# A change to a kernel

A Trainium2 kernel in raw Bass. Each change is traced through the code before it is run; then its result is given, and at the end why.

## The inputs

From the reference program:

~~~python
D_MODEL = 1024
BATCH = 1
SEQ = 256
DEPTH = 2
A_WIDTH = D_MODEL // 2
A_HEAD_DIM = 128
A_HEADS = A_WIDTH // A_HEAD_DIM
A_CHUNK = 64
B_WIDTH = D_MODEL - A_WIDTH
B_HEAD_DIM = 64
B_HEADS = B_WIDTH // B_HEAD_DIM
B_CONFIGS = ((128, 1), (512, 4), (2048, 16))
EVEN_IN = 5 * A_WIDTH + 3 * B_WIDTH
C_HEADS = 8
C_HEAD_DIM = D_MODEL // C_HEADS // 2
C_Q_BLOCK = 128
ODD_IN = 3 * D_MODEL
D_FF = 2816
N_EXPERTS = 8
TOP_K = 2
ROPE_THETA = 10000.0
LN_EPS = 1e-5
RMS_EPS = 1e-5
MASK_VALUE = -1e30
MIN_FORGET = 1e-30
DEEPNORM_ALPHA = (2 * DEPTH) ** 0.25
DEEPNORM_BETA = (8 * DEPTH) ** -0.25
N_EVEN = (DEPTH + 1) // 2
N_ODD = DEPTH // 2
F32 = jnp.float32
kernel_name = 'hybrid_hgrn2_dilated_diffattn_moe_encoder'
_drawn_inputs = setup_inputs
def setup_inputs(seed: int = 0) -> dict:
    key = jax.random.key(seed)
    keys = iter(jax.random.split(key, 32))
    D = D_MODEL
    beta = DEEPNORM_BETA
    def normal(shape, scale):
        return jax.random.normal(next(keys), shape, F32) * scale
    def gain(shape):
        return 1.0 + normal(shape, 0.02)
    even_cols = jnp.concatenate([jnp.ones((3 * A_WIDTH,), F32), jnp.full((A_WIDTH,), beta, F32),
                                 jnp.ones((A_WIDTH + 2 * B_WIDTH,), F32), jnp.full((B_WIDTH,), beta, F32)])
    odd_cols = jnp.concatenate([jnp.ones((2 * D,), F32), jnp.full((D,), beta, F32)])
    return {
        'x': normal((BATCH, SEQ, D), 1.0),
        'ev_w_in': normal((N_EVEN, D, EVEN_IN), D ** -0.5) * even_cols,
        'ev_lb_logits': normal((N_EVEN, A_WIDTH), 0.5),
        'ev_hgrn_norm': gain((N_EVEN, A_HEAD_DIM)),
        'ev_w_out': normal((N_EVEN, D, D), beta * D ** -0.5),
        'ev_ln1_g': gain((N_EVEN, D)),
        'ev_ln1_b': normal((N_EVEN, D), 0.02),
        'ev_w1': normal((N_EVEN, D, D_FF), beta * D ** -0.5),
        'ev_w3': normal((N_EVEN, D, D_FF), beta * D ** -0.5),
        'ev_w2': normal((N_EVEN, D_FF, D), beta * D_FF ** -0.5),
        'ev_ln2_g': gain((N_EVEN, D)),
        'ev_ln2_b': normal((N_EVEN, D), 0.02),
        'od_w_in': normal((N_ODD, D, ODD_IN), D ** -0.5) * odd_cols,
        'od_lambda': normal((N_ODD, 4, C_HEAD_DIM), 0.1),
        'od_subln': gain((N_ODD, 2 * C_HEAD_DIM)),
        'od_w_out': normal((N_ODD, D, D), beta * D ** -0.5),
        'od_ln1_g': gain((N_ODD, D)),
        'od_ln1_b': normal((N_ODD, D), 0.02),
        'od_router': normal((N_ODD, D, N_EXPERTS), D ** -0.5),
        'od_w1': normal((N_ODD, N_EXPERTS, D, D_FF), beta * D ** -0.5),
        'od_w3': normal((N_ODD, N_EXPERTS, D, D_FF), beta * D ** -0.5),
        'od_w2': normal((N_ODD, N_EXPERTS, D_FF, D), beta * D_FF ** -0.5),
        'od_ln2_g': gain((N_ODD, D)),
        'od_ln2_b': normal((N_ODD, D), 0.02),
    }
def setup_inputs(seed=0):
    import zlib
    import numpy as np
    out = dict(_drawn_inputs(seed))
    spreads = {}
    factors = {'ev_hgrn_norm': 8.0,
     'ev_ln2_g': 2.701,
     'od_lambda': 8.0,
     'od_subln': 37.427,
     'od_ln1_g': 7.564,
     'od_ln1_b': 16.445,
     'od_ln2_g': 22.649,
     'od_ln2_b': 23.264,
     'ev_ln2_b': 2.831}
    for name, (base, spread) in spreads.items():
        noise = np.random.default_rng([zlib.crc32(name.encode()), seed]).standard_normal(out[name].shape)
        drawn = base * np.exp(spread * noise) if base else spread * noise
        out[name] = __import__('jax').numpy.asarray(drawn.astype(out[name].dtype))
    for name, factor in factors.items():
        out[name] = (out[name] * factor).astype(out[name].dtype)
    return out
~~~

## The kernel

This version passes the check below. Parts that the changes do not touch are left out, as marked.

~~~python
import math
from contextlib import ExitStack
import numpy as np
import concourse.bass as bass
from concourse import mybir
ALU = mybir.AluOpType
ACT = mybir.ActivationFunctionType
AX_X = mybir.AxisListType.X
F32 = mybir.dt.float32
F32R = mybir.dt.float32r
U8 = mybir.dt.uint8
I32 = mybir.dt.int32
P = 128
S, D = 256, 1024
NT = S // P
KD = D // P
AH, AD = 4, 128
BH, BD = 8, 64
CH, CD = 8, 64
FF = 2816
KF = FF // P
NE = 8
EVEN_IN, ODD_IN = 4096, 3072
# ... lines 24 to 32 left out
NB = 512
NU = 352
UB = FF // NU
TILE = 1536
GT = 4
RAW = 2 * GT
G_SQ = [(2, NB)] * GT
G_UP = [(4, NU)] * GT
# ... lines 41 to 73 left out
    before = np.broadcast_to((e[None, :] < e[:, None]).astype(np.float32).reshape(1, -1), (P, NE * NE))
# ... lines 75 to 81 left out
def trunk(nc, a, c, out):
    with ExitStack() as ctx:
        sem = lambda name: ctx.enter_context(nc.semaphore(name))
# ... lines 85 to 100 left out
        xT_hi = own("xT_hi", [P, KD, S], F32R)
        xT_lo = own("xT_lo", [P, KD, S], F32R)
        small = own("small", [P, 3, P])
        ident, earlier, slots = small[:, 0, :], small[:, 1, :], small[:, 2, :]
        rope = own("rope", [P, NT, 2, BD // 2])
        stat = own("stat", [P, NT, 2, 6])
# ... lines 107 to 110 left out
        before = own("before", [P, NE, NE])
        vec = own("vec", [P, 96])
# ... lines 113 to 120 left out
        proj, o = at("proj", [P, NT, EVEN_IN], F32, o)
        levraw = nc.alloc_sbuf_tensor_at("levraw", [P, (2 * LEV_SLOTS + NL - 1) * P], F32, offset=o)
        sA, oA = at("sA", [P, NT, 1024], F32, o)
# ... lines 124 to 126 left out
        hT, oC = at("hgT", [P, 3, AH, S], F32, oB)
# ... lines 128 to 138 left out
        proj2, d1 = at("proj2", [P, NT, ODD_IN], F32, after_gains)
# ... lines 140 to 144 left out
        sub, d5 = at("sub", [P, 2 * CD], F32, d4)
        lamv, d6 = at("lamv", [P, 4, CD], F32, d5)
        sq2 = proj2[:, :, D:D + 512].rearrange("p t (h c) -> p t h c", h=4)
        on2 = proj2[:, :, D + 512:2 * D].rearrange("p t (h c) -> p t h c", h=4)
# ... lines 149 to 162 left out
        xT_f, m14 = at("xT_f", [P, KD, S], F32, m5)
# ... lines 164 to 170 left out
        psum = ctx.enter_context(nc.psum_tensor("psum", [P, 8, 512], F32))
# ... lines 172 to 176 left out
        t_ps, t_hi, t_lo = sem("t_ps"), sem("t_hi"), sem("t_lo")
        in_act, in_dve = sem("in_act"), sem("in_dve")
        ln_mv, ln_rstd = sem("ln_mv"), sem("ln_rstd")
        ln_done, mix_done = sem("ln_done"), sem("mix_done")
        up_silu, up_h = sem("up_silu"), sem("up_h")
        ht_ps, ht_hi, ht_lo = sem("ht_ps"), sem("ht_hi"), sem("ht_lo")
        g_sig, g_k, g_f, g_ln, g_hi, g_lo, g_lev = (sem(n) for n in ("g_sig", "g_k", "g_f", "g_ln", "g_hi", "g_lo", "g_lev"))
# ... lines 184 to 188 left out
        ht2_ps, ht2_act, ht2_dve = sem("ht2_ps"), sem("ht2_act"), sem("ht2_dve")
        e_ps, e_exp, e_qk, s_ps, s_ev, o_ps = (sem(n) for n in ("e_ps", "e_exp", "e_qk", "s_ps", "s_ev", "o_ps"))
        r_sq, r_ms, r_rs, r_out = (sem(n) for n in ("r_sq", "r_ms", "r_rs", "r_out"))
# ... lines 192 to 194 left out
        rt_in, bf_in, rx_act, rx_dve, m_lg, m_sel, m_ex, m_d, m_pos, more_set, xn_set = (
            sem(n) for n in ("rt_in", "bf_in", "rx_act", "rx_dve", "m_lg", "m_sel", "m_ex", "m_d", "m_pos", "more_set", "xn_set"))
        m_pick, m_ga, m_ga_hi, m_ga_lo, m_put_r, m_gt, m_cur = (
            sem(n) for n in ("m_pick", "m_ga", "m_ga_hi", "m_ga_lo", "m_put_r", "m_gt", "m_cur"))
        m_silu, m_h, m_tp, m_thi, m_tlo, m_yhi, m_ylo, m_sc, m_acc = (
            sem(n) for n in ("m_silu", "m_h", "m_tp", "m_thi", "m_tlo", "m_yhi", "m_ylo", "m_sc", "m_acc"))
        on_kept, heads_out = sem("on_kept"), sem("heads_out")
        ones_set, sub_in, lm_in, lam_s = sem("ones_set"), sem("sub_in"), sem("lm_in"), sem("lam_s")
        rows_done, out_sent = sem("rows_done"), sem("out_sent")
        def by_bank(xT, b):
            return xT[:, 4 * (b % 2):4 * (b % 2) + 4, (b // 2) * P:(b // 2 + 1) * P]
        def rawv(par, j, kc, n):
            return raw[GT * par + j][:, 0:kc * n].rearrange("p (k n) -> p k n", n=n)
        def load_group(sp, q, par, shapes, srcs, first=False):
            for j, ((kc, n), src) in enumerate(zip(shapes, srcs)):
                if not first:
                    sp.wait_ge(lo_done, 2 * GT * q + GT * (par - 2) + j + 1)
                sp.dma_start(rawv(par, j, kc, n), src).then_inc(raw_full[GT * par + j], 16)
        def split_hi(act, q, par, shapes, first=False):
            for j, (kc, n) in enumerate(shapes):
# ... lines 215 to 217 left out
                nc.scalar.copy(whi[j][:, 0:kc * n], raw[GT * par + j][:, 0:kc * n]).then_inc(hi_done, 1)
        def split_lo(dve, q, par, shapes, js=range(GT)):
            for j in js:
                kc, n = shapes[j]
                dve.wait_ge(hi_done, 2 * GT * q + GT * par + j + 1)
                nc.vector.tensor_tensor(wlo[j][:, 0:kc * n], raw[GT * par + j][:, 0:kc * n],
                                        whi[j][:, 0:kc * n].bitcast(F32), ALU.subtract).then_inc(lo_done, 1)
        def group_used(q, par):
            return 2 * GT * q + GT * (par + 1)
        def tile_products(pe, q, par, j, kc, n, k0, lhs, outs, first_k, last_k):
            pe.wait_ge(lo_done, 2 * GT * q + GT * par + j + 1)
            hi, lo = lhs
            for kk in range(kc):
# ... lines 231 to 233 left out
                for ps, t0 in outs:
                    nc.tensor.matmul(ps, hi[:, k, t0:t0 + P], w_h, start=(k == first_k), stop=False)
                    nc.tensor.matmul(ps, hi[:, k, t0:t0 + P], w_l, start=False, stop=False)
                    last = nc.tensor.matmul(ps, lo[:, k, t0:t0 + P], w_h, start=False, stop=(k == last_k))
            last.then_inc(tile_used, 1)
        Q_IN, Q_OUT, Q_UP, Q_DN, Q_IN2, Q_OUT2, Q_MOE = 0, 4, 5, 9, 11, 14, 15
# ... lines 240 to 268 left out
        def q_moe(n):
            return Q_MOE + 6 * n
# ... lines 271 to 316 left out
        def _(pool):
            n_link = [0]
            def link(ins):
                n_link[0] += 1
                ins.then_inc(pool_link, 1)
                pool.wait_ge(pool_link, n_link[0])
# ... lines 323 to 327 left out
            def rsqrt(dst, src, scale):
                link(nc.gpsimd.tensor_scalar(dst, src, scale, EPS, ALU.mult, ALU.add))
                return nc.gpsimd.tensor_tensor(dst, dst, neg_half[:, 0:dst.shape[1]], ALU.pow)
            def ln_rsqrt(i):
                for t in range(NT):
                    pool.wait_ge(ln_mv, NT * i + t + 1)
                    rsqrt(ln_rs[:, t:t + 1], mv[:, t, 1:2], 1.0).then_inc(ln_rstd, 1)
            def rotate(src, t, tmp, done):
# ... lines 336 to 346 left out
                nc.gpsimd.tensor_tensor(half[:, :, 0, :], Ah[:, :, 0, :], Bh[:, :, 1, :], ALU.subtract).then_inc(done, 1)
                nc.gpsimd.tensor_tensor(half[:, :, 1, :], Ah[:, :, 1, :], Bh[:, :, 0, :], ALU.add).then_inc(done, 1)
# ... lines 349 to 359 left out
            for t in range(NT):
# ... lines 361 to 363 left out
                nc.gpsimd.tensor_tensor(v, v, hnorm[:, None, :].broadcast_to([P, AH, AD]), ALU.mult).then_inc(gate_c, 1)
            pool.wait_ge(g_k, 1)
            pool.wait_ge(g_f, 1)
            pool.wait_ge(in_act, 7)
            pool.wait_ge(in_dve, 7)
            for u, (t, col) in enumerate((t, col) for t in range(NT) for col in (QB, KB)):
                if u:
                    pool.wait_ge(rope_done, 2 * u)
                rotate(proj[:, t, col:col + 512], t, ropeT, rope_done)
            def rms_heads(r, on, gain, dst):
                pool.wait_ge(r_ms, r + 1)
                link(rsqrt(vec[:, 40:48], vec[:, 32:40], 1.0 / AD))
                rs = vec[:, 40:48].rearrange("p (t h) -> p t h", h=4)[:, :, :, None].broadcast_to([P, NT, 4, 128])
                link(nc.gpsimd.tensor_tensor(on, on, rs, ALU.mult))
                nc.gpsimd.tensor_tensor(dst.rearrange("p t (h c) -> p t h c", h=4), on, gain, ALU.mult).then_inc(heads_out, 1)
            rms_heads(0, on0, proj[:, :, GA:GA + 512].rearrange("p t (h c) -> p t h c", h=4), proj[:, :, 0:512])
# ... lines 380 to 384 left out
            pool.dma_start(sub[:], a["od_subln"][0].partition_broadcast(P)).then_inc(sub_in, 16)
# ... lines 386 to 388 left out
            for u, (col, t) in enumerate((col, t) for col in (0, D) for t in range(NT)):
                if t == 0:
                    pool.wait_ge(in_act, 10 + 2 * col // D)
                    pool.wait_ge(in_dve, 10 + 2 * col // D)
                if u:
# ... lines 394 to 401 stand in the diff
            load_gains(3, "od_ln2_g", "od_ln2_b")
            ln_rsqrt(3)
        @block.scalar
        def _(act):
            def transposed_hi(i):
                for b in range(4):
                    act.wait_ge(t_ps, 4 * i + b + 1)
                    nc.scalar.copy(by_bank(xT_hi, b), psum[:, 4 + b, :].rearrange("p (k s) -> p k s", s=P)).then_inc(t_hi, 1)
            def keep_square(sq, on, ready, value):
                act.wait_ge(ready, value)
                nc.scalar.copy(on, psum[:, 6:8, :].rearrange("p t (h c) -> p t h c", h=4)).then_inc(on_kept, 1)
                act.wait_ge(on_kept, 1 if on is on0 else 2)
                nc.scalar.activation(sq, on, ACT.Square).then_inc(r_sq, 1)
            transposed_hi(0)
            split_hi(act, Q_IN, 0, G_SQ, first=True)
            act.wait_ge(lb_d, 1)
            nc.scalar.activation(lbs[:, 0, :], lbs[:, 0, :], ACT.Exp).then_inc(lb_e, 1)
            def in_block(q, par, dst, col, after):
                after()
                act.wait_ge(tile_used, group_used(q, par))
                nc.scalar.copy(dst[:, 0, bass.ds(col, NB)], psum[:, 2 * par, :]).then_inc(in_act, 1)
            def even_block(b):
                q, par = Q_IN + b // 2, b % 2
                nxt = (q, 1) if par == 0 else (q + 1, 0)
                in_block(q, par, proj, b * NB, lambda: split_hi(act, *nxt, G_SQ))
            for b in range(3):
                even_block(b)
            act.wait_ge(in_dve, 3)
            act.wait_ge(in_act, 3)
            act.wait_ge(g_lev, 2)
            nc.scalar.activation(sB[:], proj[:, :, ZF:ZF + 1024], ACT.Sigmoid, scale=-1.0).then_inc(g_sig, 1)
            nc.scalar.activation(sA[:], proj[:, :, ZF:ZF + 1024], ACT.Sigmoid).then_inc(g_sig, 1)
            even_block(3)
            even_block(4)
            act.wait_ge(in_dve, 5)
            act.wait_ge(in_act, 5)
            nc.scalar.activation(sga[:], proj[:, :, GA:GA + 512], ACT.Sigmoid).then_inc(g_sig, 1)
            act.wait_ge(g_f, 1)
# ... lines 440 to 454 stand in the diff
                                     psum[:, 0:4, :].rearrange("p b (d l c) -> p b d l c", d=2, l=2)[:, :, :, n % 2, :],
                                     ACT.Exp).then_inc(e_exp, 1)
            for b in (0, 2):
                act.wait_ge(bt_ps, b + 1)
                nc.scalar.copy(qkT[:, 2 * b:2 * b + 2, :].rearrange("p k s -> p (k s)"), psum[:, b, :]).then_inc(bt_act, 1)
            keep_square(sq0, on0, o_ps, 1)
            def move_probs(h):
# ... lines 462 to 464 left out
                nc.scalar.copy(pT[h % 2][:].rearrange("p s t -> p (s t)"), psum[:, 4 + h % 2, :]).then_inc(b_te, 1)
            for h in range(BH):
                act.wait_ge(b_nm, h + 1)
                for t in range(NT):
                    nc.scalar.activation(zP[h % 2][:, t, :], zP[h % 2][:, t, :], ACT.Exp,
                                         bias=vec[:, 16 + 2 * h + t:17 + 2 * h + t],
                                         accum_out=vec[:, 48 + 2 * h + t:49 + 2 * h + t]).then_inc(b_p, 1)
# ... lines 472 to 490 left out
            def hidden_hi(g):
                act.wait_ge(ht_ps, g + 1)
                nc.scalar.copy(hT_hi[:, 2 * g:2 * g + 2, :].rearrange("p k s -> p (k s)"), psum[:, g % 4, :]).then_inc(ht_hi, 1)
# ... lines 494 to 509 left out
            def queries_keys(half):
                for b in (0, 2):
                    act.wait_ge(bt_ps, 4 + 4 * half + b + 1)
                    k0 = 8 * half + 2 * b
                    nc.scalar.copy(qkT2[:, k0:k0 + 2, :].rearrange("p k s -> p (k s)"), psum[:, 4 + b, :]).then_inc(bt_act, 1)
# ... lines 515 to 519 left out
            nc.scalar.activation(vec[:, 90:92], vec[:, 88:90], ACT.Exp).then_inc(lam_x, 1)
            def map_exps(h):
# ... lines 522 to 525 left out
                for u in range(4):
                    nc.scalar.activation(eP[p][:, u // 2, u % 2, :], psum[:, 2 * p + u // 2, (u % 2) * S:(u % 2 + 1) * S],
                                         ACT.Exp, bias=vec[:, 16 + 4 * p + u:17 + 4 * p + u], scale=CD ** -0.5,
                                         accum_out=vec[:, 48 + 4 * p + u:49 + 4 * p + u]).then_inc(c_e, 1)
            def move_maps(h):
# ... lines 531 to 533 left out
                nc.scalar.copy(aT[h % 2][:].rearrange("p s t -> p (s t)"), psum[:, 4 + h % 2, :]).then_inc(c_te, 1)
            map_exps(0)
            map_exps(1)
            for h in range(CH):
                move_maps(h)
                if h + 2 < CH:
                    map_exps(h + 2)
# ... lines 541 to 551 stand in the diff
            act.wait_ge(m_d, 1)
            nc.scalar.activation(route[:, 4], route[:, 3], ACT.Exp).then_inc(m_ex, 1)
            def gather_hi(n):
                for b in range(2):
                    act.wait_ge(m_ga, 2 * n + b + 1)
                    nc.scalar.copy(xe_hi[:, 4 * b:4 * b + 4, :].rearrange("p k s -> p (k s)"), psum[:, 4 + b, :]).then_inc(m_ga_hi, 1)
            def keep_map(n, first=False):
# ... lines 559 to 561 left out
                nc.scalar.copy(put_next[:], psum[:, 6, 2 * P:4 * P]).then_inc(m_put_r, 1)
                nc.scalar.copy(slot_gate[:, 0:1], psum[:, 6, 0:1]).then_inc(m_put_r, 1)
            def turn_hi(n, g):
                k0, kc, bank, _ = TURNS[g]
                act.wait_ge(m_tp, 6 * n + g + 1)
                nc.scalar.copy(hTe_hi[:, k0:k0 + kc, :].rearrange("p k s -> p (k s)"), psum[:, bank, 0:kc * P]).then_inc(m_thi, 1)
# ... lines 568 to 572 left out
            def expert(n, last):
                q0 = q_moe(n)
                for b in range(1, UB):
                    block_e(n, b)
                    if b == GATHER_AFTER and not last:
                        keep_map(n + 1)
                    if b in TURN_AFTER:
                        turn_hi(n, TURN_AFTER[b])
                if not last:
                    gather_hi(n + 1)
                turn_hi(n, 5)
                split_hi(act, q0 + 4, 1, G_DN[1])
                split_hi(act, q0 + 5, 0, G_DN[0])
                for half in range(2):
                    if half:
                        split_hi(act, q0 + 5, 1, G_DN[1])
                        if not last:
                            split_hi(act, q0 + 6, 0, G_UP)
                    act.wait_ge(tile_used, group_used(q0 + 4 + half, 1))
                    act.wait_ge(m_cur, n + 1)
                    nc.scalar.activation(y_hi[:, half * NB:(half + 1) * NB], psum[:, 2 * half, :], ACT.Copy,
                                         scale=slot_gate[:, 1:2]).then_inc(m_yhi, 1)
                if not last:
                    block_e(n + 1, 0)
# ... lines 597 to 612 left out
        def _(dve):
            n_link = [0]
            def link(ins):
                n_link[0] += 1
                ins.then_inc(dve_link, 1)
                dve.wait_ge(dve_link, n_link[0])
            def transposed_lo(i):
                for b in range(4):
                    dve.wait_ge(t_hi, 4 * i + b + 1)
                    nc.vector.tensor_tensor(by_bank(xT_lo, b), psum[:, 4 + b, :].rearrange("p (k s) -> p k s", s=P),
                                            by_bank(xT_hi, b).bitcast(F32), ALU.subtract).then_inc(t_lo, 1)
# ... lines 624 to 627 left out
            def mean_var(t):
                nc.vector.bn_aggr(mv[:, t, :], stat[:, t, :, :].rearrange("p a b -> p (a b)")).then_inc(ln_mv, 1)
            def normalize(i, t):
# ... lines 631 to 635 left out
                nc.vector.tensor_tensor(v, v, gains[:, 1, :], ALU.add).then_inc(ln_done, 1)
# ... lines 637 to 647 left out
            def sum_squares(r, sq):
                dve.wait_ge(r_sq, r + 1)
                nc.vector.tensor_reduce(vec[:, 32:40].rearrange("p (t h) -> p t h", h=4), sq, AX_X, ALU.add).then_inc(r_ms, 1)
# ... lines 651 to 653 left out
            nc.vector.tensor_tensor(lbs[:, 0, :], lbs[:, 0, :], lbs[:, 0, :], ALU.subtract).then_inc(lb_d, 1)
# ... lines 655 to 659 left out
            def in_block(q, par, dst, col):
                dve.wait_ge(tile_used, group_used(q, par))
                nc.vector.tensor_copy(dst[:, 1, bass.ds(col, NB)], psum[:, 2 * par + 1, :]).then_inc(in_dve, 1)
            def even_block(b):
                q, par = Q_IN + b // 2, b % 2
                split_lo(dve, *((q, 1) if par == 0 else (q + 1, 0)), G_SQ)
                in_block(q, par, proj, b * NB)
            sBv = sB[:].rearrange("p t (d c) -> p (t d) c", d=2)
            sAv = sA[:].rearrange("p t (d c) -> p (t d) c", d=2)
            lb = lbs[:, 0:1, :].broadcast_to([P, 4, 512])
            one_lb = lbs[:, 1:2, :].broadcast_to([P, 4, 512])
# ... lines 671 to 677 left out
            nc.vector.tensor_tensor(sBv, sBv, one_lb, ALU.mult).then_inc(g_k, 1)
            dve.wait_ge(g_sig, 2)
            link(nc.vector.tensor_tensor(sAv, sAv, one_lb, ALU.mult))
            even_block(4)
            link(nc.vector.tensor_tensor(sAv, sAv, lb, ALU.add))
# ... lines 683 to 694 stand in the diff
                dve.wait_ge(e_exp, n + 1)
                if n >= 2:
                    dve.wait_ge(s_ps, n - 1)
                if n == 0:
                    dve.wait_ge(ht2_act, 3)
                    dve.wait_ge(ht2_dve, 3)
                if li:
                    cut = lambda v: v.rearrange("p a (b f m) -> p a b f m", f=2, m=m)
                    tiles = lambda v: cut(v.rearrange("p h (t c) -> p (h t) c", t=NT))
                    q_, kf, kb = (tiles(hT[:, i, 2 * pair:2 * pair + 2, :]) for i in range(3))
                    Ef, Eb = (cut(expE[n % 2][:, :, d, :]) for d in range(2))
                    Qn, Kn = (tiles(qk2[n % 2][:, i, :, :]) for i in range(2))
                else:
                    cut = lambda v: v.rearrange("p h (b f m) -> p h b f m", f=2, m=m)
                    q_, kf, kb = (cut(hT[:, i, 2 * pair:2 * pair + 2, :]) for i in range(3))
                    Ef, Eb = (expE[n % 2][:, :, d, :].rearrange("p (h b f) m -> p h b f m", b=1, f=2) for d in range(2))
                    Qn, Kn = (cut(qk2[n % 2][:, i, :, :]) for i in range(2))
                for out_, in_, e, f in ((Qn, q_, Ef, 1), (Qn, q_, Eb, 0), (Kn, kf, Ef, 0), (Kn, kb, Eb, 1)):
                    ins = nc.vector.tensor_tensor(out_[:, :, :, f, :], in_[:, :, :, f, :], e[:, :, :, f, :], ALU.mult)
                ins.then_inc(e_qk, 1)
            def keep_scores(n):
                li, pair = unit(n)
                dve.wait_ge(s_ps, n + 1)
                src = psum[:, 4 + n % 2, :].rearrange("p (h i c) -> p h i c", h=2, i=2)
# ... lines 719 to 739 left out
            for h in range(BH):
# ... lines 741 to 746 left out
                nc.vector.tensor_scalar(vec[:, 16 + 2 * h:18 + 2 * h], vec[:, 2 * h:2 * h + 2], -1.0, None,
                                        ALU.mult).then_inc(b_nm, 1)
# ... lines 749 to 754 left out
            for t in range(NT):
# ... lines 756 to 758 left out
                ins.then_inc(mix_done, 1)
# ... lines 760 to 769 left out
            def up_blocks(q, last=False):
                for par in range(2):
# ... lines 772 to 779 left out
                    nc.vector.tensor_tensor(h_nat[:, :, bass.ds(b * NU, NU)], silu[:],
                                            psum[:, 4 * par + 2:4 * par + 4, 0:NU], ALU.mult).then_inc(up_h, 1)
            def hidden_lo(g):
                dve.wait_ge(ht_hi, g + 1)
                dst = slice(2 * g, 2 * g + 2)
                nc.vector.tensor_tensor(hT_lo[:, dst, :].rearrange("p k s -> p (k s)"), psum[:, g % 4, :],
                                        hT_hi[:, dst, :].rearrange("p k s -> p (k s)").bitcast(F32),
                                        ALU.subtract).then_inc(ht_lo, 1)
# ... lines 788 to 811 left out
            nc.vector.tensor_reduce(vec[:, 88:90], lam4[:, :, 0, :], AX_X, ALU.add).then_inc(lam_s, 1)
# ... lines 813 to 828 left out
            def map_max(h):
                p = h % 2
                dve.wait_ge(c_s, h + 1)
                link(nc.vector.tensor_reduce(vec[:, 4 * p:4 * p + 4],
                                             psum[:, 2 * p:2 * p + 2, :].rearrange("p m (t s) -> p (m t) s", t=2), AX_X, ALU.max))
                nc.vector.tensor_scalar(vec[:, 16 + 4 * p:20 + 4 * p], vec[:, 4 * p:4 * p + 4], -(CD ** -0.5), None,
                                        ALU.mult).then_inc(c_mx, 1)
            def combine(h):
# ... lines 837 to 840 left out
                link(nc.vector.reciprocal(vec[:, 64 + 4 * p:68 + 4 * p], vec[:, 48 + 4 * p:52 + 4 * p]))
                link(nc.vector.tensor_scalar(vec[:, 80 + 2 * p:82 + 2 * p], vec[:, 66 + 4 * p:68 + 4 * p], vec[:, 92:93], None, ALU.mult))
                for t in range(NT):
                    link(nc.vector.tensor_scalar(eP[p][:, 1, t, :], eP[p][:, 1, t, :], vec[:, 80 + 2 * p + t:81 + 2 * p + t], None, ALU.mult))
                    ins = nc.vector.scalar_tensor_tensor(aP[p][:, t, :], eP[p][:, 0, t, :], vec[:, 64 + 4 * p + t:65 + 4 * p + t],
                                                         eP[p][:, 1, t, :], ALU.mult, ALU.add)
# ... lines 847 to 849 left out
            for h in range(CH):
                combine(h)
                if h + 2 < CH:
                    map_max(h + 2)
# ... lines 854 to 871 stand in the diff
            both = lambda i: cmp[:, i].rearrange("p t a b -> p (t a b)")
            other = route[:, LG, :, None, :].broadcast_to([P, NT, NE, NE])
            mine = route[:, LG, :, :, None].broadcast_to([P, NT, NE, NE])
            nc.vector.tensor_tensor(cmp[:, 0], other, mine, ALU.is_gt)
            link(nc.vector.tensor_tensor(cmp[:, 1], other, mine, ALU.is_equal))
            link(nc.vector.tensor_tensor(cmp[:, 1], cmp[:, 1], before[:, None, :, :].broadcast_to([P, NT, NE, NE]), ALU.mult))
            link(nc.vector.tensor_tensor(both(0), both(0), both(1), ALU.add))
            flat = lambda i: route[:, i].rearrange("p t e -> p (t e)")
            link(nc.vector.tensor_reduce(flat(GTR), cmp[:, 0].rearrange("p t a b -> p (t a) b"), AX_X, ALU.add))
            nc.vector.tensor_scalar(flat(SEL), flat(GTR), 2.0, None, ALU.is_lt).then_inc(m_sel, 1)
            link(nc.vector.tensor_reduce(route[:, TOP, :, 0], route[:, LG], AX_X, ALU.max))
            nc.vector.tensor_tensor(route[:, DIF], route[:, LG], route[:, TOP, :, 0:1].broadcast_to([P, NT, NE]),
                                    ALU.subtract).then_inc(m_d, 1)
            dve.wait_ge(m_ex, 1)
            dve.wait_ge(m_sel, 1)
            link(nc.vector.tensor_tensor(route[:, EXS], route[:, EXS], route[:, SEL], ALU.mult))
            link(nc.vector.tensor_reduce(route[:, TOP, :, 1], route[:, EXS], AX_X, ALU.add))
            link(nc.vector.reciprocal(route[:, TOP, :, 2], route[:, TOP, :, 1]))
            link(nc.vector.tensor_tensor(route[:, GATE], route[:, EXS], route[:, TOP, :, 2:3].broadcast_to([P, NT, NE]), ALU.mult))
            dve.wait_ge(m_pos, 1)
            link(nc.vector.tensor_scalar(flat(POS), psum[:, 1, 0:NT * NE], 1.0, None, ALU.add))
# ... lines 893 to 899 left out
            def gather_lo(n):
                for b in range(2):
                    dve.wait_ge(m_ga_hi, 2 * n + b + 1)
                    dst = slice(4 * b, 4 * b + 4)
                    nc.vector.tensor_tensor(xe_lo[:, dst, :].rearrange("p k s -> p (k s)"), psum[:, 4 + b, :],
                                            xe_hi[:, dst, :].rearrange("p k s -> p (k s)").bitcast(F32),
                                            ALU.subtract).then_inc(m_ga_lo, 1)
# ... lines 907 to 910 left out
            def turn_lo(n, g):
                k0, kc, bank, _ = TURNS[g]
                dve.wait_ge(m_thi, 6 * n + g + 1)
                nc.vector.tensor_tensor(hTe_lo[:, k0:k0 + kc, :].rearrange("p k s -> p (k s)"), psum[:, bank, 0:kc * P],
                                        hTe_hi[:, k0:k0 + kc, :].rearrange("p k s -> p (k s)").bitcast(F32),
                                        ALU.subtract).then_inc(m_tlo, 1)
            def block_e(n, b):
                split_lo(dve, *up_group(n, b + 1), up_shapes(b + 1))
                dve.wait_ge(m_silu, 8 * n + b + 1)
                nc.vector.tensor_tensor(h_e[:, b * NU:(b + 1) * NU], silu_e[:, b % 2, :], psum[:, 2 * (b % 2) + 1, 0:NU],
                                        ALU.mult).then_inc(m_h, 1)
            def add_half(n, half):
                cols = slice(half * NB, (half + 1) * NB)
# ... lines 924 to 930 stand in the diff
                    pick_tokens(n + 1, e + 1)
                for b in range(1, UB):
                    block_e(n, b)
                    if b in TURN_AFTER:
                        turn_lo(n, TURN_AFTER[b])
                if not last:
                    gather_lo(n + 1)
                turn_lo(n, 5)
                split_lo(dve, q0 + 4, 1, G_DN[1])
                split_lo(dve, q0 + 5, 0, G_DN[0])
                for half in range(2):
# ... lines 942 to 947 stand in the diff
                    dve.wait_ge(m_yhi, 2 * n + half + 1)
                    nc.vector.scalar_tensor_tensor(y_lo[:, cols], psum[:, 2 * half, :], slot_gate[:, 1:2],
                                                   y_hi[:, cols].bitcast(F32), ALU.mult, ALU.subtract).then_inc(m_ylo, 1)
                if not last:
                    block_e(n + 1, 0)
                add_half(n, 1)
# ... lines 954 to 960 stand in the diff
            make_current(0)
            nc.vector.memset(mv[:, 0, :], 0.0).then_inc(m_h, 1)
            nc.vector.memset(mv[:, 1, :], 0.0).then_inc(m_h, 1)
            nc.vector.memset(stat[:], 0.0).then_inc(m_acc, 1)
            dve.wait_ge(xn_set, 1)
            link(nc.vector.tensor_scalar(x[:], x[:], ALPHA, None, ALU.mult))
# ... lines 967 to 974 stand in the diff
                    split_lo(dve, q_moe(e + NE), 0, G_UP)
                    dve.wait_ge(m_gt, e + NE)
                    pick_tokens(e + NE, e)
                    gather_lo(e + NE)
                    make_current(e + NE)
# ... lines 980 to 995 stand in the diff
                        for kk in range(4):
                            ins = nc.tensor.transpose(psum[:, 4 + 2 * t + kb, kk * P:(kk + 1) * P], src(4 * kb + kk, t), ident)
                        ins.then_inc(t_ps, 1)
            def last_group(q, shapes, k0s, lhs, bank, last_k):
# ... lines 1000 to 1018 left out
            def square_block(q, par, bank):
                for j in range(GT):
                    tile_products(pe, q, par, j, 2, NB, 2 * j, (xT_hi, xT_lo),
                                  [(psum[:, bank + t, :], t * P) for t in range(NT)], 0, KD - 1)
            pe.wait_ge(x_in, 16)
            pe.wait_ge(const_in, 16)
            transpose_chunks(x_chunk)
# ... lines 1026 to 1062 stand in the diff
                            m = lev[:, d, slot:slot + 2, :].rearrange("p l c -> p (l c)")
                            nc.tensor.matmul(dst, lf_hi[:, t, d, h * AD:(h + 1) * AD], m, start=True, stop=False)
                            ins = nc.tensor.matmul(dst, lf_lo[:, t, d, h * AD:(h + 1) * AD], m, start=False, stop=True)
# ... lines 1066 to 1071 stand in the diff
                    pe.wait_ge(e_qk, n + 1)
                for hh in range(2):
                    h = 2 * pair + hh
                    for i in range(2):
                        dst = psum[:, 4 + n % 2, hh * S + i * P:hh * S + i * P + P]
                        ts, tt = (i, 1 - i) if li == 0 else (i, i)
                        if n < 2 * NL:
                            q_, k_ = (qk2[n % 2][:, w, hh, :] for w in range(2))
                            ins = nc.tensor.matmul(dst, k_[:, ts * P:(ts + 1) * P], q_[:, tt * P:(tt + 1) * P], start=True, stop=True)
                        else:
                            q_ = hT[:, 0, h, tt * P:(tt + 1) * P]
                            nc.tensor.matmul(dst, hT[:, 1, h, ts * P:(ts + 1) * P], q_, start=True, stop=False)
                            ins = nc.tensor.matmul(dst, hT[:, 2, h, ts * P:(ts + 1) * P], q_, start=False, stop=True)
# ... lines 1085 to 1128 left out
            def b_values(h):
# ... lines 1130 to 1132 left out
                for t in range(NT):
                    for sc in range(NT):
                        ins = nc.tensor.matmul(psum[:, 6 + t, h * BD:(h + 1) * BD], pT[h % 2][:, sc, t * P:(t + 1) * P],
                                               proj[:, sc, VB + h * BD:VB + (h + 1) * BD], start=(sc == 0), stop=(sc == NT - 1))
# ... lines 1137 to 1139 left out
            for h in range(BH):
                if h + 3 < BH:
                    b_scores(h + 3)
                b_turn(h)
                if h:
# ... lines 1145 to 1152 stand in the diff
            transpose_chunks(x_chunk, norm=0)
            pe.wait_ge(t_lo, 12)
            def up_block(q, par, wait):
                if wait:
                    pe.wait_ge(up_h, 2 * q + par - 1)
                for j in range(GT):
                    tile_products(pe, Q_UP + q, par, j, 4, NU, 4 * (j % 2), (xT_hi, xT_lo),
# ... lines 1160 to 1162 left out
            with pe.Fori(1, 4) as q:
# ... lines 1164 to 1205 left out
            for b in range(2, 6):
                pe.wait_ge(in_act, 8 + b - 1)
                pe.wait_ge(in_dve, 8 + b - 1)
# ... lines 1209 to 1214 left out
            pe.wait_ge(in_act, 14)
            pe.wait_ge(in_dve, 14)
# ... lines 1217 to 1232 left out
            def map_values(h):
# ... lines 1234 to 1236 left out
                for t in range(NT):
                    for sc in range(NT):
                        ins = nc.tensor.matmul(psum[:, 6 + t, (h % 4) * 128:(h % 4 + 1) * 128], aT[h % 2][:, sc, t * P:(t + 1) * P],
                                               proj2[:, sc, 2 * D + h * 128:2 * D + (h + 1) * 128], start=(sc == 0), stop=(sc == NT - 1))
# ... lines 1241 to 1243 left out
            for h in range(CH):
                if h + 2 < CH:
                    map_scores(h + 2)
                map_turn(h)
                if h:
# ... lines 1249 to 1264 stand in the diff
            ins.then_inc(m_lg, 1)
            SEL = 5
            pe.wait_ge(m_sel, 1)
            pe.wait_ge(ones_set, 1)
# ... lines 1269 to 1274 left out
            def gather(n):
# ... lines 1276 to 1282 left out
                for t in range(NT):
                    ins = nc.tensor.transpose(psum[:, 6, 2 * P + t * P:3 * P + t * P], pick[:, t, :], ident)
# ... lines 1285 to 1311 left out
            def expert(n, last):
                q0 = q_moe(n)
                for b in range(1, UB):
                    block_e(n, b)
                    if b == GATHER_AFTER:
                        pe.wait_ge(m_acc, 2 * n + 1)
                        if not last:
                            gather(n + 1)
                    if b in TURN_AFTER:
                        g = TURN_AFTER[b]
                        pe.wait_ge(m_h, 8 * n + b + 2)
                        if g == 0 and not last:
                            pe.wait_ge(m_put_r, 2 * n + 4)
                        if g >= 2:
                            pe.wait_ge(m_tlo, 6 * n + g - 1)
                        turn_hidden_e(n, g)
                for half in range(2):
                    for part in range(2):
                        if half and part:
                            if not last:
                                pe.wait_ge(m_ga_lo, 2 * n + 4)
                            scatter(n, 0)
                        for j, (kc, w) in enumerate(G_DN[part]):
                            k0 = DN_K0[part][j]
                            if not half:
                                done = [g for g, (c0, _, _, _) in enumerate(TURNS) if c0 < k0 + kc]
                                pe.wait_ge(m_tlo, 6 * n + len(done))
                            tile_products(pe, q0 + 4 + half, part, j, kc, w, k0, (hTe_hi, hTe_lo),
                                          [(psum[:, 2 * half, :], 0)], 0, KF - 1)
                            if not half and not part and j == 0:
                                pe.wait_ge(m_h, 8 * n + 10)
                                turn_hidden_e(n, 5)
                if not last:
                    first_block(n + 1)
                scatter(n, 1)
# ... lines 1347 to 1354 left out
            with pe.If(flag):
                with pe.Fori(NE, 2 * NE) as n:
                    pe.wait_ge(m_acc, 2 * n + 1)
# ... lines 1358 to 1367 left out
    arrays, ins, consts = {}, {}, {}
# ... lines 1369 to 1371 left out
        ins[name] = nc.dram_tensor(f"in_{name}", v.shape, mybir.dt.from_np(v.dtype), kind="ExternalInput").ap()
# ... lines 1373 to 1378 left out
~~~

## The check

Each version is built for the chip and then run in the instruction-level simulator with its race detector on. The run must end, and the outputs must be finite and agree with the reference within bounds. A version can fail by a data race, a semaphore race, a deadlock, NaN or inf, wrong values, a read of memory that it has not written, or a refusal by the build. The simulator fills memory that was never written with NaN and refuses most reads of bytes that still belong to an earlier tile.

## Change 1, to the kernel above

~~~diff
--- before.py
+++ after.py
@@ -394,8 +394,9 @@
                     pool.wait_ge(rope2_pool, 2 * u)
                 rotate(proj2[:, t, col:col + D], t, rtP, rope2_pool)
             rms_heads(1, on2, sub[:, None, None, :].broadcast_to([P, NT, 4, 128]), proj2[:, :, 0:512])
-            pool.wait_ge(r_ms, 3)
-            rsqrt(vec[:, 40:48], vec[:, 32:40], 1.0 / AD).then_inc(r_rs, 1)
+            for t in range(NT):
+                pool.wait_ge(r_ms, 3 + t)
+                rsqrt(vec[:, 40 + 4 * t:44 + 4 * t], vec[:, 32 + 4 * t:36 + 4 * t], 1.0 / AD).then_inc(r_rs, 1)
             ln_rsqrt(2)
             pool.wait_ge(ln_done, NT * 3)
             nc.gpsimd.memset(ones[:], 1.0).then_inc(ones_set, 1)
@@ -440,15 +441,17 @@
             nc.scalar.activation(sA[:], sA[:], ACT.Ln).then_inc(g_ln, 1)
             for b in range(5, 8):
                 even_block(b)
+                if b < 7:
+                    for i in ((0, 1) if b == 5 else (2,)):
+                        act.wait_ge(ht2_ps, 2 * i + 1)
+                        nc.scalar.copy(hT[:, i, 0:2, :].rearrange("p h s -> p (h s)"), psum[:, 4 + 2 * i % 4, :]).then_inc(ht2_act, 1)
             act.wait_ge(g_ln, 1)
-            nc.scalar.copy(xT_hi[:].rearrange("p k s -> p (k s)"), sA[:].rearrange("p t c -> p (t c)")).then_inc(g_hi, 1)
-            for b in range(0, 6, 2):
-                act.wait_ge(ht2_ps, b + 1)
-                nc.scalar.copy(hT[:, b // 2, 0:2, :].rearrange("p h s -> p (h s)"), psum[:, b, :]).then_inc(ht2_act, 1)
+            for t in range(NT):
+                nc.scalar.copy(xT_hi[:, 4 * t:4 * t + 4, :].rearrange("p k s -> p (k s)"), sA[:, t, :]).then_inc(g_hi, 1)
             for n in range(2 * NL):
                 act.wait_ge(e_ps, n // 2 + 1)
                 if n == 0:
-                    act.wait_ge(g_lo, 1)
+                    act.wait_ge(g_lo, 2)
                 if n >= 2:
                     act.wait_ge(e_qk, n - 1)
                 nc.scalar.activation(expE[n % 2][:].rearrange("p b d c -> p b d c"),
@@ -541,11 +544,13 @@
                 if h == 4:
                     keep_square(sq2, on2, c_av, 4)
             act.wait_ge(c_av, 8)
-            nc.scalar.activation(sq2, psum[:, 6:8, :].rearrange("p t (h c) -> p t h c", h=4), ACT.Square).then_inc(r_sq, 1)
+            act.wait_ge(heads_out, 2)
+            for t in range(NT):
+                nc.scalar.activation(sq2[:, t], psum[:, 6 + t, :].rearrange("p (h c) -> p h c", h=4), ACT.Square).then_inc(r_sq, 1)
             transposed_hi(4)
             split_hi(act, Q_OUT2, 1, G_SQ)
             split_hi(act, q_moe(0), 0, G_UP)
-            for b in (0, 2):
+            for b in range(3):
                 act.wait_ge(t_ps, 20 + b + 1)
                 nc.scalar.copy(by_bank(xT_f, b), psum[:, 4 + b, :].rearrange("p (k s) -> p k s", s=P)).then_inc(rx_act, 1)
             nc.scalar.copy(xn[:], x[:]).then_inc(xn_set, 1)
@@ -683,12 +688,15 @@
             nc.vector.tensor_scalar(sAv, sAv, MIN_FORGET, None, ALU.max).then_inc(g_f, 1)
             for b in range(5, 8):
                 even_block(b)
-            dve.wait_ge(g_hi, 1)
-            nc.vector.tensor_tensor(xT_lo[:].rearrange("p k s -> p (k s)"), sA[:].rearrange("p t c -> p (t c)"),
-                                    xT_hi[:].rearrange("p k s -> p (k s)").bitcast(F32), ALU.subtract).then_inc(g_lo, 1)
-            for b in range(1, 6, 2):
-                dve.wait_ge(ht2_ps, b + 1)
-                nc.vector.tensor_copy(hT[:, b // 2, 2:4, :].rearrange("p h s -> p (h s)"), psum[:, b, :]).then_inc(ht2_dve, 1)
+                if b < 7:
+                    for i in ((0, 1) if b == 5 else (2,)):
+                        dve.wait_ge(ht2_ps, 2 * i + 2)
+                        nc.vector.tensor_copy(hT[:, i, 2:4, :].rearrange("p h s -> p (h s)"), psum[:, 5 + 2 * i % 4, :]).then_inc(ht2_dve, 1)
+            for t in range(NT):
+                dve.wait_ge(g_hi, t + 1)
+                nc.vector.tensor_tensor(xT_lo[:, 4 * t:4 * t + 4, :].rearrange("p k s -> p (k s)"), sA[:, t, :],
+                                        xT_hi[:, 4 * t:4 * t + 4, :].rearrange("p k s -> p (k s)").bitcast(F32),
+                                        ALU.subtract).then_inc(g_lo, 1)
             def scale_pair(n):
                 li, pair = unit(n)
                 m = LEVELS[li]
@@ -854,18 +862,21 @@
                 if h == 5:
                     sum_squares(1, sq2)
             dve.wait_ge(heads_out, 2)
-            sum_squares(2, sq2)
-            dve.wait_ge(r_rs, 1)
-            rs = vec[:, 40:48].rearrange("p (t h) -> p t h", h=4)[:, :, :, None].broadcast_to([P, NT, 4, 128])
-            link(nc.vector.tensor_tensor(on2, psum[:, 6:8, :].rearrange("p t (h c) -> p t h c", h=4), rs, ALU.mult))
-            nc.vector.tensor_tensor(proj2[:, :, 512:1024].rearrange("p t (h c) -> p t h c", h=4), on2,
-                                    sub[:, None, None, :].broadcast_to([P, NT, 4, 128]), ALU.mult).then_inc(mix_done, 1)
+            for t in range(NT):
+                dve.wait_ge(r_sq, 3 + t)
+                nc.vector.tensor_reduce(vec[:, 32 + 4 * t:36 + 4 * t], sq2[:, t], AX_X, ALU.add).then_inc(r_ms, 1)
+            for t in range(NT):
+                dve.wait_ge(r_rs, t + 1)
+                link(nc.vector.tensor_tensor(on2[:, t], psum[:, 6 + t, :].rearrange("p (h c) -> p h c", h=4),
+                                             vec[:, 40 + 4 * t:44 + 4 * t, None].broadcast_to([P, 4, 128]), ALU.mult))
+                nc.vector.tensor_tensor(proj2[:, t, 512:1024].rearrange("p (h c) -> p h c", h=4), on2[:, t],
+                                        sub[:, None, :].broadcast_to([P, 4, 128]), ALU.mult).then_inc(mix_done, 1)
             transposed_lo(4)
             out_projection(2, Q_OUT2, (q_moe(0), 0, G_UP))
             LG, GTR, TOP, DIF, EXS, SEL, GATE, POS = range(8)
-            for b in (1, 3):
-                dve.wait_ge(t_ps, 20 + b + 1)
-                nc.vector.tensor_copy(by_bank(xT_f, b), psum[:, 4 + b, :].rearrange("p (k s) -> p k s", s=P)).then_inc(rx_dve, 1)
+            dve.wait_ge(t_ps, 24)
+            nc.vector.tensor_copy(by_bank(xT_f, 3), psum[:, 7, :].rearrange("p (k s) -> p k s", s=P)).then_inc(rx_dve, 1)
+            split_lo(dve, q_moe(0), 0, G_UP, js=(1, 2, 3))
             dve.wait_ge(m_lg, 1)
             link(nc.vector.tensor_copy(route[:, LG], psum[:, 0, 0:NT * NE].rearrange("p (t e) -> p t e", e=NE)))
             dve.wait_ge(bf_in, 16)
@@ -924,7 +935,11 @@
                 dve.wait_ge(m_sc, 2 * n + half + 1)
                 nc.vector.tensor_tensor(x[:, :, cols], x[:, :, cols], psum[:, 4 + 2 * half:6 + 2 * half, :],
                                         ALU.add).then_inc(m_acc, 1)
-            def expert(n, e, last):
+            def statistics(half):
+                dve.wait_ge(m_acc, 2 * NE + half)
+                for t in range(NT):
+                    nc.vector.bn_stats(stat[:, t, half, :], x[:, t, half * NB:(half + 1) * NB])
+            def expert(n, e, last, end=False):
                 q0 = q_moe(n)
                 if not last:
                     dve.wait_ge(m_gt, n + 1)
@@ -942,6 +957,8 @@
                     if half:
                         split_lo(dve, q0 + 5, 1, G_DN[1])
                         add_half(n, 0)
+                        if end:
+                            statistics(0)
                         if not last:
                             split_lo(dve, q0 + 6, 0, G_UP)
                     cols = slice(half * NB, (half + 1) * NB)
@@ -954,7 +971,6 @@
                 if not last:
                     make_current(n + 1)
             pick_tokens(0, 0)
-            split_lo(dve, q_moe(0), 0, G_UP, js=(1, 2, 3))
             link(nc.vector.tensor_reduce(route[:, TOP, 0, 3:4], psum[:, 2, 0:NE], AX_X, ALU.max))
             nc.vector.tensor_scalar(more[:], route[:, TOP, 0, 3:4], float(P), None, ALU.is_gt).then_inc(more_set, 1)
             gather_lo(0)
@@ -967,8 +983,8 @@
             block_e(0, 0)
             with dve.Fori(0, NE - 1) as n:
                 expert(n, n, False)
-            expert(NE - 1, NE - 1, True)
-            dve.wait_ge(m_acc, 2 * NE + 1)
+            expert(NE - 1, NE - 1, True, end=True)
+            statistics(1)
             flag = dve.value_load(more[0:1, 0:1], min_val=0, max_val=1)
             with dve.If(flag):
                 with dve.Fori(0, NE) as e:
@@ -980,16 +996,20 @@
                     block_e(e + NE, 0)
                     expert(e + NE, e, True)
                 dve.wait_ge(m_acc, 4 * NE + 1)
+                for t in range(NT):
+                    for half in range(2):
+                        link(nc.vector.bn_stats(stat[:, t, half, :], x[:, t, half * NB:(half + 1) * NB]))
+            link(nc.vector.memset(vec[:, 0:1], 0.0))
             for t in range(NT):
-                for half in range(2):
-                    link(nc.vector.bn_stats(stat[:, t, half, :], x[:, t, half * NB:(half + 1) * NB]))
                 mean_var(t)
             for t in range(NT):
                 normalize(3, t)
         @block.tensor
         def _(pe):
-            def transpose_chunks(src, ts=range(NT), norm=None):
+            def transpose_chunks(src, ts=range(NT), norm=None, mixed=None):
                 for t in ts:
+                    if mixed is not None:
+                        pe.wait_ge(mix_done, mixed + t + 1)
                     if norm is not None:
                         pe.wait_ge(ln_done, NT * norm + t + 1)
                     for kb in range(2):
@@ -1026,37 +1046,41 @@
             pe.wait_ge(t_lo, 4)
             for par in range(2):
                 square_block(Q_IN, par, 2 * par)
-            with pe.Fori(1, 4) as q:
-                for par in range(2):
-                    pe.wait_ge(in_act, 2 * q + par - 1)
-                    pe.wait_ge(in_dve, 2 * q + par - 1)
-                    square_block(Q_IN + q, par, 2 * par)
-            pe.wait_ge(in_act, 8)
-            pe.wait_ge(in_dve, 8)
-            for i in range(3):
-                if i == 1:
-                    pe.wait_ge(g_k, 1)
+            def queries_keys_hgrn(i):
                 for hp in range(2):
+                    if i == 2:
+                        pe.wait_ge(ht2_dve if hp else ht2_act, 1)
                     for hh in range(2):
                         for t in range(NT):
                             h = 2 * hp + hh
                             src = proj[:, t, h * AD:(h + 1) * AD] if i == 0 else sB[:, t, (i - 1) * 512 + h * AD:(i - 1) * 512 + (h + 1) * AD]
-                            ins = nc.tensor.transpose(psum[:, 2 * i + hp, hh * S + t * P:hh * S + t * P + P], src, ident)
+                            ins = nc.tensor.transpose(psum[:, 4 + 2 * i % 4 + hp, hh * S + t * P:hh * S + t * P + P], src, ident)
                     ins.then_inc(ht2_ps, 1)
+            for b in range(2, 8):
+                pe.wait_ge(in_act, b - 1)
+                pe.wait_ge(in_dve, b - 1)
+                square_block(Q_IN + b // 2, b % 2, 2 * (b % 2))
+                if b == 5:
+                    pe.wait_ge(g_k, 1)
+                    queries_keys_hgrn(0)
+                    queries_keys_hgrn(1)
+                if b == 6:
+                    queries_keys_hgrn(2)
+            pe.wait_ge(in_act, 8)
+            pe.wait_ge(in_dve, 8)
             lf_hi = xT_hi[:].rearrange("p k s -> p (k s)").rearrange("p (t d c) -> p t d c", t=2, d=2)
             lf_lo = xT_lo[:].rearrange("p k s -> p (k s)").rearrange("p (t d c) -> p t d c", t=2, d=2)
             def exponents(u):
                 lp, pair = u // 2, u % 2
                 if u == 0:
-                    pe.wait_ge(g_lo, 1)
                     pe.wait_ge(g_lev, 1)
-                    pe.wait_ge(ht2_act, 3)
-                    pe.wait_ge(ht2_dve, 3)
                 else:
                     pe.wait_ge(e_exp, 2 * u)
-                for hh in range(2):
-                    h = 2 * pair + hh
-                    for t in range(NT):
+                for t in range(NT):
+                    if u == 0:
+                        pe.wait_ge(g_lo, t + 1)
+                    for hh in range(2):
+                        h = 2 * pair + hh
                         for d in range(2):
                             dst = psum[:, 2 * hh + t, d * S:(d + 1) * S]
                             slot = 2 * t if lp == 0 else 2 + 2 * lp
@@ -1066,6 +1090,9 @@
                 ins.then_inc(e_ps, 1)
             def scores(n):
                 li, pair = unit(n)
+                if n == 0:
+                    pe.wait_ge(ht2_act, 3)
+                    pe.wait_ge(ht2_dve, 3)
                 if n >= 2:
                     pe.wait_ge(s_ev, n - 1)
                 if n < 2 * NL:
@@ -1145,8 +1172,7 @@
                     b_values(h - 1)
             b_values(BH - 1)
             pe.wait_ge(heads_out, 1)
-            pe.wait_ge(mix_done, 2)
-            transpose_chunks(lambda k, t: proj[:, t, k * P:(k + 1) * P])
+            transpose_chunks(lambda k, t: proj[:, t, k * P:(k + 1) * P], mixed=0)
             pe.wait_ge(t_lo, 8)
             square_block(Q_OUT, 0, 0)
             last_group(Q_OUT, G_SQ, [2 * j for j in range(GT)], (xT_hi, xT_lo), 2, KD - 1)
@@ -1249,16 +1275,16 @@
                     map_values(h - 1)
             map_values(CH - 1)
             pe.wait_ge(heads_out, 2)
-            pe.wait_ge(mix_done, 3)
-            transpose_chunks(lambda k, t: proj2[:, t, k * P:(k + 1) * P])
+            transpose_chunks(lambda k, t: proj2[:, t, k * P:(k + 1) * P], mixed=2)
             pe.wait_ge(t_lo, 20)
             square_block(Q_OUT2, 0, 0)
             last_group(Q_OUT2, G_SQ, [2 * j for j in range(GT)], (xT_hi, xT_lo), 2, KD - 1)
             pe.wait_ge(rt_in, 16)
             for t in range(NT):
                 transpose_chunks(x_chunk, ts=(t,), norm=2)
-                pe.wait_ge(rx_act, t + 1)
-                pe.wait_ge(rx_dve, t + 1)
+                pe.wait_ge(rx_act, 2 + t)
+                if t:
+                    pe.wait_ge(rx_dve, 1)
                 for k in range(KD):
                     ins = nc.tensor.matmul(psum[:, 0, t * NE:(t + 1) * NE], xT_f[:, k, t * P:(t + 1) * P], router[:, k, :],
                                            start=(k == 0), stop=(k == KD - 1))
~~~

### Trace

1. Hunks in order.
   - Pool: one `rsqrt` becomes two, on vec 40+4t from 32+4t, with `r_ms` waits 3 and 4 and `r_rs` 1 and 2.
   - ACT even part: ht2 copies move between blocks 5 and 6 (PSUM banks 4, 6, 4), the `xT_hi` copy is split by t, and the `g_lo` wait becomes 2.
   - ACT odd part: two squares by t behind `heads_out` 2; `xT_f` copies for b = 0, 1, 2.
   - DVE even part: ht2 copies move (banks 5, 7, 5); `xT_lo` is split by t.
   - DVE odd part: reductions and normalisation by t, one `mix_done` each; the `xT_f` copy for b = 3 only; `split_lo` js 1..3 moves up.
   - DVE end: `statistics(half)`, the `end` flag, four linked `bn_stats` inside `dve.If(flag)`, and a linked memset of `vec[:, 0:1]` after it.
   - PE: `mixed` waits, unrolled input blocks with `queries_keys_hgrn`, `exponents` with t outermost, ht2 waits in `scores`, and new `rx_act`/`rx_dve` waits.

2. ht2 banks. `4 + 2 * i % 4 + hp` gives 4,5 for i=0, 6,7 for i=1 and 4,5 for i=2. ACT reads 4,6,4 and DVE reads 5,7,5, matching `ht2_ps` values 2i+1 and 2i+2. Does i=2 overwrite unread data? `pe.wait_ge(ht2_dve if hp else ht2_act, 1)` requires the i=0 copy of that same bank first. `square_block` uses banks 0 to 3, and the start transposes in 4 to 7 are drained by `t_lo` 4. No bank is shared.

3. Can the interleaving lock? PE at b=5 has `in_act` and `in_dve` at 4, so `proj` columns 0:512 (block 0) are complete. Its products need `lo_done` of group (2,1), made by DVE `even_block(4)`, which follows `g_k` in DVE order.
   - ACT `even_block(5)` splits (3,0), evacuates block 5, then waits `ht2_ps` 1 and 3. PE signals those after block 5 with nothing more needed from ACT.
   - Block 6 needs (3,0), already split on both engines before their ht2 copies. Block 6 precedes i=2, and ACT waits `ht2_ps` 5 only after evacuating block 6.
   - Block 7 needs (3,1), split in `even_block(6)` before that wait. The chain advances.

4. Early hT writes. `levraw` starts at `sA`'s offset, but ACT passed `g_lev` 2 before writing `sB`, and the transposes follow `g_k`. Other placements are in lines left out. `ropeT` scratch could already overlap these copies in time in the old order, since Pool needed only block 7.

5. `xT_hi` by t: `xT_hi[:, 4t:4t+4, :]` is 4×256 = 1024, equal to `sA[:, t, :]`. Block 7's evacuation on ACT shows PE has finished reading the old xT. DVE waits `g_hi` t+1 and PE waits `g_lo` t+1 before reading slice t. ACT's first `expE` write waits `g_lo` 2. The exponent loop fills banks 0, 2, 1, 3, each (hi, lo) group finishing before the next `start=True`. `scores(0)` waits both ht2 counts at 3 before bank 4. Closed.

6. Odd normalisation. `r_sq` reaches 2 before the new squares and then 3 and 4; `r_ms` likewise 3 and 4; `r_rs` 1 and 2.
   - Does DVE overwrite vec 32:40 while Pool reads it? `dve.wait_ge(heads_out, 2)` stays, and Pool's linked reads precede that increment.
   - By the time DVE reads bank 6 it has already waited `r_sq` 4, so ACT has left banks 6 and 7.
   - `neg_half[:, 0:4]` follows `dst.shape[1]`. `mix_done` is 2 after the even layer, then 3 and 4, matching mixed=2.
   - Transposes for t=0 write banks 4,5 while DVE may read bank 7. Those for t=1 write 6,7 only after `mix_done` 4.

7. Even `mixed=0`: waits 1 and 2, with `heads_out` 1 kept. The body of the DVE t loop is left out. Values leave `b_values` in bank 6+t, and t=0 transposes use only 4,5.

8. Router: at t=0 `rx_act` 2 means b=0,1. At t=1, `rx_act` 3 and `rx_dve` 1 mean b=2,3. All of `by_bank`'s quarters are covered. The earlier `split_lo` needs `hi_done` from `split_hi(act, q_moe(0), 0, G_UP)`, which ACT issues before its xT_f copies, so no cycle arises there.

9. Statistics values. `m_acc` is 1 from the memset plus 2 per expert. After half 0 of expert 7 it is 1+14+1 = 16 = 2·NE, and after half 1 it is 17. The x columns read are final in the first pass.

10. Unlinked `bn_stats`, then `bn_aggr`: is there a stale read? The Trainium skill's Vector page states that a same-engine read after write needs a semaphore or an intervening op. The linked memset after the If supplies both, and `cmp[:, 0]` relies on the same shape in the passing code. `vec[:, 0:1]` has no remaining reader from `map_max`.

11. What does that link wait for? `link` does `n_link[0] += 1`, increments `dve_link` by one, and waits for the Python total. Python walks the body of `with dve.If(flag):` once at build time whatever the flag. The new body calls `link(nc.vector.bn_stats(...))` NT×2 = 4 times, so with N before the If the count is N+4 after its body. The next line, `link(nc.vector.memset(vec[:, 0:1], 0.0))`, waits `dve_link` ≥ N+5.
    - Taken: four run-time increments plus one give N+5.
    - Not taken: only the memset increments, giving N+1. The wait needs four more, and DVE, stopped at it, is the engine whose links make them.
    The old code kept these four links after the If, where they ran on both paths. No Else adds four.

12. Is the flag zero on this input? `more` is 1 only if an expert has more than P = 128 tokens. 256 tokens × 2 choices over 8 experts average 64. The `od_ln1_b` shift (about 0.33) is small beside a gain of about 7.6, so a common bias hardly tilts the routing. Token-to-token correlation from the attention could raise the peak, but doubling the mean looks unlikely. Moving `statistics` into the first pass also pays only when the second pass is skipped.

13. Weighing: bank sharing, counts and ordering in the other hunks close. The unbalanced `dve_link` count is certain whenever the overflow branch is skipped, the likely case. DVE would then stop before `mean_var`, Pool would wait on `ln_mv`, and the output would never be sent. The forecast is a hang; a pass remains possible if some expert exceeds 128 tokens.

Verdict before the run: it deadlocks (chance of passing: 10 in 100).

### Result

The version deadlocked.

~~~text
DeadlockException: Deadlock detected!
simulate(): machine quiescent with 11 timeline(s) still parked — deadlock:
  Core 0: DVE waits for an instruction of its own.
  The program has branches, so an instruction said to be still to come may never run.
  Core 0: DVE is stuck at I-4511 (BNStatsAggregate, kernel.py:634): dve_link (Sem121) is 122 and must be >= 126. DVE I-4515 (TensorScalarPtr, kernel.py:639) would add 1, but comes 3 instructions after this wait, on the same engine; 3 more instructions would add to it.
  Core 0: PL is stuck at I-1010 (TensorScalarPtr, kernel.py:329): ln_mv (Sem128) is 6 and must be >= 7. DVE I-4511 (BNStatsAggregate, kernel.py:634) would add 1, but DVE is stuck at it; 1 more instruction would add to it.
  Core 0: ACT is stuck at I-9318 (EventSemaphore): barrier_Pool_Activation_PE_DVE_SP_release (Sem97) is 0 and must be >= 1. PL I-9327 (EventSemaphore) would add 4, but comes 7 instructions after I-1010, where PL is stuck.
  Core 0: PE is stuck at I-9
~~~

## Trying a fix

Step 11 found it: N is 121, so the skipped branch leaves dve_link at 122, while the wait after the memset, shown at BNStatsAggregate, needs 126. The four bn_stats inside `dve.If(flag)` must leave the link count; the memset's link after the If serves both paths.

~~~diff
--- before.py
+++ after.py
@@ -999,5 +999,5 @@
                 for t in range(NT):
                     for half in range(2):
-                        link(nc.vector.bn_stats(stat[:, t, half, :], x[:, t, half * NB:(half + 1) * NB]))
+                        nc.vector.bn_stats(stat[:, t, half, :], x[:, t, half * NB:(half + 1) * NB])
             link(nc.vector.memset(vec[:, 0:1], 0.0))
             for t in range(NT):
~~~

The branch now adds nothing to the Python total or to dve_link, so the memset's wait becomes 122 on either path and mean_var can run. The statistics become ordered by that later linked instruction, as `cmp[:, 0]` already is. The remaining risk is a race or a wrong value that the deadlock hid, for instance among left-out placements or in the final normalisation. A pass is likely. Chance of passing: 84 in 100.

The patched version passed the check.

The pass confirms that the count now balances on the skipped path. The taken path was not run, nor the patched version on a chip. The patch cures the fault and gives up only the links between the branch's four `bn_stats`; the first pass's statistics keep their place. "must leave the link count" is too strong: the four linked `bn_stats` could instead stand after the If, as before the change, which would give up the early statistics.

## Why change 1 failed

The body of a runtime `If` is walked once at build time, so when the branch is skipped, a later wait on a build-time total that the body raised comes up short unless the skipped path adds matching increments. The rule comes from `link` in the code and from the message. Before the change the linked `bn_stats` stood after the If, on both paths.

A chip would hang too, since on the skipped path the only instructions left that raise `dve_link` come after the wait on the same engine.

On the taken path the linked memset still stands between the `bn_stats` and `mean_var`.

The trace in hindsight. Step 11 decided it. Two steps hold slips that decide nothing. Step 1 puts all the ht2 copies between blocks 5 and 6, but the i=2 copies come after block 6, as step 3 has it. Step 4 says that Pool needed block 7, but `in_act` 7 and `in_dve` 7 are reached at block 6, counting from block 0; its conclusion about the old order still holds. Step 12 was an estimate of the routing; the message settles that the branch was skipped on this input. Step 13's chain, with DVE stopped and Pool waiting on `ln_mv`, matches the message. Step 4 rested partly on left-out placements and step 7 on a left-out loop body. The patched version keeps every other line of the change, so those doubts brought no failure under this check.

To carry over. When a helper keeps a build-time count for semaphore waits, check that a runtime `If` adds nothing to it inside its body, or that the skipped path raises the semaphore as much without adding to the build-time count again; moving linked instructions into a branch breaks the later waits on that count whenever the branch is skipped.
